# A change to a kernel

A Trainium2 kernel in Tile. Each change is traced through the code before it is run; then its result is given, and at the end why.

## The inputs

From the reference program:

~~~python
D_MODEL = 1024
BATCH = 1
SEQ = 512
DEPTH = 1
CHUNK = 64
QBLOCK = 128
SB_HEADS = 8
SB_HEAD_DIM = 64
SB_WIDTH = SB_HEADS * SB_HEAD_DIM
HG_HEADS = 8
HG_KDIM = 64
HG_VDIM = 64
HG_WIDTH = HG_HEADS * HG_KDIM
HG_VWIDTH = HG_HEADS * HG_VDIM
N_BRANCHES = 2
N_GROUPS = 4
EXPERTS_PER_GROUP = 4
N_EXPERTS = N_GROUPS * EXPERTS_PER_GROUP
TOP_K_INNER = 2
D_EXPERT = 512
IN_COLS = 3 * SB_WIDTH + 2 * HG_WIDTH + 2 * HG_VWIDTH + N_BRANCHES * D_MODEL
EPS = 1e-6
MEM_LEN = 256
RET_HEADS = 8
RET_DK = 64
RET_DV = 64
RET_CHUNK = 128
RET_WIDTH = RET_HEADS * RET_DV
RET_THETA_BASE = 10000.0
DIFF_HEADS = 4
DIFF_DQK = 64
DIFF_DV = 2 * DIFF_DQK
DIFF_WIDTH = DIFF_HEADS * DIFF_DV
Q_BLOCK = 128
MIX_WIDTH = RET_WIDTH + DIFF_WIDTH
RET_QK_COLS = RET_HEADS * RET_DK
DIFF_QK_COLS = DIFF_HEADS * 2 * DIFF_DQK
IN_SIZES = (RET_QK_COLS, RET_QK_COLS, RET_WIDTH, RET_WIDTH, DIFF_QK_COLS, DIFF_QK_COLS, DIFF_WIDTH)
XATTN_HEADS = 4
XATTN_DH = D_MODEL // XATTN_HEADS
def setup_inputs(seed=0):
    out = dict(first_inputs(seed))
    for name, value in second_inputs(seed + 1).items():
        if name != "x":
            out[name + "_2"] = value
    return out
def setup_inputs(seed=0):
    import zlib
    import numpy as np
    out = dict(_drawn_inputs(seed))
    spreads = {}
    factors = {'hg_norm_g': 3.816,
     'b_router_group': 3.286,
     'b_router_expert': 4.951,
     'diff_q_gain_2': 5.593,
     'diff_k_gain_2': 4.491,
     'diff_subln_2': 6.119,
     'group_scale_2': 4.301,
     'norm_x_2': 8.0,
     'norm_mem_2': 8.0,
     'xq_gain_2': 8.0,
     'xk_gain_2': 8.0,
     'norm_ffn_2': 13.956}
    for name, (base, spread) in spreads.items():
        noise = np.random.default_rng([zlib.crc32(name.encode()), seed]).standard_normal(out[name].shape)
        drawn = base * np.exp(spread * noise) if base else spread * noise
        out[name] = __import__('jax').numpy.asarray(drawn.astype(out[name].dtype))
    for name, factor in factors.items():
        out[name] = (out[name] * factor).astype(out[name].dtype)
    return out
~~~

## The kernel

This version passes the check below. Parts that the changes do not touch are left out, as marked.

~~~python
import math
from contextlib import ExitStack
import numpy as np
import concourse.bass as bass
import concourse.tile as tile
from concourse import mybir
F32 = mybir.dt.float32
F32R = mybir.dt.float32r
BF = mybir.dt.bfloat16
U8 = mybir.dt.uint8
I32 = mybir.dt.int32
AF = mybir.ActivationFunctionType
OP = mybir.AluOpType
AX = mybir.AxisListType.X
# ... lines 15 to 17 left out
S = 512
NT = 4
# ... lines 20 to 29 left out
def shape_constants():
    p = np.arange(128)[:, None]
    f = np.arange(128)[None, :]
    c = {}
    f32 = np.float32
    c["ident"] = (p == f).astype(f32)
    c["ones64"] = (p // 64 == f // 64).astype(f32)
    c["tri"] = (p >= f).astype(f32)
    c["strict"] = (p < f).astype(f32)
    c["neg_sb"] = np.where(p >= f, f32(NEG), f32(0))
    c["neg_df"] = np.where(f > p, f32(NEG), f32(0))
    c["slot"] = np.broadcast_to(f, (128, 128)).astype(f32)
    blk = np.broadcast_to(np.arange(4)[None, :, None], (128, 4, 1))
    pos = np.broadcast_to(p[:, :, None], (128, 4, 1))
    c["tok"] = np.concatenate([pos, blk, np.ones_like(blk)], 2).reshape(128, 12).astype(f32)
    c["spare"] = (S + p).astype(f32)
    c["eid"] = np.broadcast_to(np.arange(16)[None, :], (128, 16)).astype(f32)
    names = ["ident", "ones64", "tri", "strict", "neg_sb", "neg_df", "slot", "tok", "eid", "spare"]
# ... lines 48 to 51 left out
    small = np.ascontiguousarray(np.concatenate([c[n] for n in names], 1), dtype=f32)
    t = np.arange(S)
    seg = np.broadcast_to((t % 128 != 0)[None, :], (128, S)).astype(f32)
    u = np.arange(S)[None, :] - p
    rel = np.where(u >= 0, u, 1e9).astype(f32)
    half = 32
    inv = (f32(1.0) / (f32(10000.0) ** np.linspace(0.0, 1.0, half, dtype=f32))).astype(f32)
    ang = (t.astype(f32)[:, None] * inv[None, :]).astype(f32)
    cos = np.cos(ang).astype(f32).T
    sin = np.sin(ang).astype(f32).T
    ct = np.concatenate([cos, cos, cos, cos], 0)
    st = np.concatenate([-sin, sin, -sin, sin], 0)
    big = np.ascontiguousarray(np.concatenate([seg, rel, ct, st], 1), dtype=f32)
    masks = []
    for m in (1, 2, 4, 8, 16):
        masks.append((p // (2 * m) == np.arange(64)[None, :] // m) & (p % (2 * m) < m))
    lev = np.ascontiguousarray(np.concatenate(masks, 1), dtype=f32)
    return {"c_small": small, "c_big": big, "c_mask": lev}, off
# ... lines 70 to 72 left out
def body(tc, a, out):
    nc = tc.nc
    V, A, T, G = nc.vector, nc.scalar, nc.tensor, nc.gpsimd
    es = ExitStack()
    def pool(name, bufs, side=None, space=None, stack=None):
# ... lines 78 to 86 left out
                          reason="order")
    cp = pool("cp", 1)
    sp = pool("sp", 2)
    wp = pool("wp", 1)
    hp = pool("hp", 1)
    ps = pool("ps", 1, space=PSUM)
    dp = pool("dp", 1, space=DRAM)
    banks = [ExitStack(), None]
# ... lines 95 to 101 stand in the diff
        return ps.tile([128, 512], F32, name=name, tag=tag, bufs=2)
    def psum2():
        return banks[1][0].tile([128, 2, 512], F32, name="ps2", tag="at2", bufs=banks[1][2])
    def new_hT():
        return (hp.tile([128, 8, S], F32R, name="hTh"), hp.tile([128, 8, S], F32R, name="hTl"))
    x_in = a["x"][0]
    st1 = ExitStack()
    jp = pool("j1", 2, side="right", stack=st1)
# ... lines 110 to 112 left out
    def gain_row(n):
        g = sp.tile([128, D], F32, name="gain", bufs=1)
        nc.scalar.dma_start(g, bcast_row(a[n], D))
        return g
    xin = [jp.tile([128, D], F32, name="xin", bufs=4) for _ in range(NT)]
    g1 = sp.tile([128, D], F32, name="gain", bufs=1)
# ... lines 119 to 122 left out
    for t in range(1, NT):
        nc.sync.dma_start(xin[t], x_in[t * 128:(t + 1) * 128, :])
        if t > 1:
            raw0.append(wp.tile([128, 8, 128], F32, name="wraw", tag="wraw", bufs=3))
# ... lines 127 to 132 left out
    epsc = cp.tile([128, 1], F32, name="epsc")
    V.memset(epsc, EPS)
    onec = cp.tile([128, 1], F32, name="onec")
# ... lines 136 to 139 left out
    ident = cp.tile([128, 128], F32, name="ident")
    V.tensor_copy(ident, cs("ident"))
    CE = 1024
    def split(src, nk, ncol, raw=None, after=None, new=None, tags=(("whi", 4), ("wlo", 4))):
# ... lines 144 to 146 left out
            w = new(nk, ncol) if new else wp.tile([128, nk, ncol], F32, name="wraw", tag="wraw", bufs=3)
            nc.sync.dma_start(w, src)
        hi, lo = (wp.tile([128, nk, ncol], F32R, name=t, tag=t, bufs=n) for t, n in tags)
        i1 = A.copy(hi, w)
# ... lines 151 to 157 left out
    def load(w2, k0, nk, c0, ncol, after=None, new=None):
# ... lines 159 to 162 left out
    def mm3(o, lh, ll, rh, rl, first, last):
        T.matmul(o, lh, rh, start=first, stop=False)
        T.matmul(o, lh, rl, start=False, stop=False)
        T.matmul(o, ll, rh, start=False, stop=last)
    def ws(w2, nk, c0, ntile, x, n, evac, lead=0, raws=()):
# ... lines 168 to 170 left out
        for j in range(ntile):
# ... lines 172 to 177 left out
            cc = slice((j % per) * 128, (j % per) * 128 + 128)
            if j < lead:
                if j == 0:
                    firsts = []
                o = psum("mm")
                firsts.append((o, wh, wl, cc))
                if j == lead - 1:
                    for hf in range(2):
                        t0, t1 = hf * n // 2, (hf + 1) * n // 2
                        for o, wh, wl, cc in firsts:
                            for k in range(nk):
                                mm3(o[:, t0:t1], wh[:, k, cc], wl[:, k, cc], xh[k][:, t0:t1], xl[k][:, t0:t1],
# ... lines 190 to 193 left out
            o = psum("mm")
            for k in range(nk):
                mm3(o[:, :n], wh[:, k, cc], wl[:, k, cc], xh[k][:, :n], xl[k][:, :n], k == 0, k == nk - 1)
            evac(j, o[:, :n])
    def ts(w2, nk, c0, ntok, x, evac, by_token=True, tag="mm", after=None, korder=None, new=None):
        xh, xl = parts(x)
        kk = CE // 512
        ks = korder or list(range(0, nk, kk))
        def part(o, w, k0, t):
            wh, wl = w
            for k in range(kk):
                mm3(o, xh[k0 + k][:, t * 128:(t + 1) * 128], xl[k0 + k][:, t * 128:(t + 1) * 128],
                    wh[:, k, :], wl[:, k, :], k0 == ks[0] and k == 0, k0 == ks[-1] and k == kk - 1)
        if by_token:
            ch = [load(w2, k0, kk, c0, 512, after, new) for k0 in ks]
            for t in range(ntok):
                o = psum(tag)
# ... lines 211 to 213 left out
        else:
            o = [psum(tag[t] if isinstance(tag, list) else tag) for t in range(ntok)]
            for k0 in ks:
                w = load(w2, k0, kk, c0, 512, after, new)
# ... lines 218 to 221 left out
    def hilo(hi, lo, src):
        A.copy(hi, src)
        last_lo[:] = [V.tensor_sub(lo, src, hi.bitcast(F32))]
    last_lo = []
    def normed(xrow, g, p, pre=None):
        ss = sp.tile([128, 1], F32, name="ss", bufs=4)
        lr = sp.tile([128, 1], F32, name="lnr", bufs=4)
        q = sp.tile([128, 1], F32, name="rstd", bufs=4)
        j = p.tile([128, D], F32, name="hn", bufs=2)
        if pre is None:
            A.activation(j, xrow, AF.Square, accum_out=ss)
        else:
            A.activation(j[:, 512:], xrow[:, 512:], AF.Square, accum_out=ss)
        A.activation(lr, ss, AF.Ln, bias=epsc if pre is None else pre, scale=1.0 / D)
        A.activation(q, lr, AF.Exp, scale=-0.5)
        h = p.tile([128, D], F32, name="hn", bufs=2)
        for c in (0, 512):
            V.scalar_tensor_tensor(h[:, c:c + 512], xrow[:, c:c + 512], q, g[:, c:c + 512], op0=OP.mult, op1=OP.mult)
        return h
    def half_ss(xrow, p):
        ss = sp.tile([128, 1], F32, name="ss", bufs=4)
        j = p.tile([128, 512], F32, name="hj", bufs=1)
        A.activation(j, xrow[:, :512], AF.Square, accum_out=ss)
        pre = sp.tile([128, 1], F32, name="pre", bufs=4)
        V.tensor_scalar(pre, ss, 1.0 / D, EPS, op0=OP.mult, op1=OP.add)
        return pre
    def transposed(h, t, put, tag="tp"):
        for c0 in (0, 4):
            o = psum(tag).rearrange("p (c t) -> p c t", c=4)
            for c in range(4):
                T.transpose(o[:, c, :], h[:, (c0 + c) * 128:(c0 + c + 1) * 128], ident)
# ... lines 253 to 257 left out
    def rms_bcast(m, n, p, w=S, rbufs=2, name="rb"):
        q = p.tile([128, S], F32, name=name, bufs=rbufs)[:, :w]
        A.activation(q, m, AF.Ln, bias=epsc, scale=1.0 / n)
        A.activation(q, q, AF.Exp, scale=-0.5)
        return q
    def sums(tag, ones, *sq):
        w = sq[0].shape[1]
        m = psum2()[:, 0, :w] if tag == "at2" else psum(tag)[:, :w]
        for i, q in enumerate(sq):
            T.matmul(m, ones, q, start=(i == 0), stop=(i == len(sq) - 1))
        return m
# ... lines 269 to 271 left out
    ones64r = cp.tile([128, 128], F32R, name="ones64r")
    order(V.tensor_copy(ones64r, cs("ones64")), last_lo[0])
    ones64 = ones64r.bitcast(F32)
    eid = cp.tile([128, 16], F32, name="eid")
    order(V.tensor_copy(eid, cs("eid")), last_lo[0])
    spare = cp.tile([128, 1], F32, name="spare")
    order(V.tensor_copy(spare, cs("spare")), last_lo[0])
    rows = ip.tile([128, 128], F32, name="rows")
    G.memset(rows, 0.0)
# ... lines 281 to 292 left out
        r += 1
    pr = psum("tp")
    T.transpose(pr[:, :128], rows, ident)
    cols = cp.tile([128, 128], F32, name="cols")
    order(V.tensor_copy(cols, pr[:, :128]), last_lo[0])
    def col(n, i=0):
        return cols[:, RO[n] + i:RO[n] + i + 1]
    identb = cp.tile([128, 128], BF, name="identb")
    order(V.tensor_copy(identb, ident), last_lo[0])
    negsb = cp.tile([128, 128], BF, name="negsb")
    order(V.tensor_copy(negsb, cs("neg_sb")), last_lo[0])
    negdf = cp.tile([128, 128], F32, name="negdf")
    order(V.tensor_copy(negdf, cs("neg_df")), last_lo[0])
    strictb = cp.tile([128, 128], BF, name="strictb")
    order(V.tensor_copy(strictb, cs("strict")), last_lo[0])
    slotb = cp.tile([128, 128], BF, name="slotb")
    order(V.tensor_copy(slotb, cs("slot")), last_lo[0])
    tokb = cp.tile([128, NT, 3], BF, name="tokb")
    order(V.tensor_copy(tokb, cs("tok").rearrange("p (b c) -> p b c", c=3)), last_lo[0])
    onesb = cp.tile([128, 128], BF, name="onesb")
    G.memset(onesb, 1.0)
    tri = cp.tile([128, 128], F32R, name="tri")
    order(V.tensor_copy(tri, cs("tri")), last_lo[0])
    onesr = cp.tile([128, 128], F32R, name="onesr")
    order(V.tensor_copy(onesr, onesb), last_lo[0])
    onesf = onesr.bitcast(F32)
    lo_ = RO["hg_lb_logits"]
    l0, l1 = cols[:, lo_:lo_ + 4], cols[:, lo_ + 4:lo_ + 8]
    lbt = cp.tile([128, 5, 4], F32, name="lbt")
# ... lines 322 to 325 left out
    A.activation(lbt[:, 1:3, :], lbt[:, 1:3, :], AF.Exp)
    V.tensor_add(lmx, le0, le1)
    V.reciprocal(lmx, lmx)
    V.tensor_mul(lb, le0, lmx)
    V.tensor_scalar(oml, lb, -1.0, 1.0, op0=OP.mult, op1=OP.add)
# ... lines 331 to 335 left out
    ls = cp.tile([128, 2], F32, name="ls")
    V.reduce_sum(ls, lp, axis=AX)
    A.activation(ls, ls, AF.Exp)
    lam = cp.tile([128, 1], F32, name="lam")
    V.scalar_tensor_tensor(lam, ls[:, 0:1], 0.2, ls[:, 1:2], op0=OP.add, op1=OP.subtract)
    gdf = cp.tile([128, 4], F32, name="gdf")
    V.tensor_scalar(gdf, cols[:, RO["group_scale_2"] + 4:RO["group_scale_2"] + 8], col("diff_subln_2"), 1.0 - 0.2,
                    op0=OP.mult, op1=OP.mult)
    gq8 = cp.tile([128, 1], F32, name="gq8")
    V.tensor_scalar(gq8, col("diff_q_gain_2"), 0.125, None, op0=OP.mult)
    ini.close()
    st1.close()
    at = ExitStack()
    yp = pool("yp", 1, stack=at)
    yhg = [yp.tile([128, 4, S], F32R, name=f"yhg{i}") for i in range(2)]
    ysb = [yp.tile([128, 4, S], F32R, name=f"ysb{i}") for i in range(2)]
    slp = pool("slp", 1, stack=at)
    def slot(name):
        return slp.tile([128, S], F32, name=name, tag="sl", bufs=NSL)
    w_in = a["w_in"][0]
    hgst = ExitStack()
    hg = pool("hg", 1, side="right", stack=hgst)
    segf = hg.tile([128, S], F32, name="lf", bufs=1)
    nc.scalar.dma_start(segf, a["c_big"][:, 0:S])
    seg = hg.tile([128, S], BF, name="seg")
    V.tensor_copy(seg, segf)
    mk = hg.tile([128, 5, 8, 64], U8, name="mk")
    mf = hg.tile([128, S], F32, name="lf", bufs=1)[:, :320]
    nc.scalar.dma_start(mf, a["c_mask"])
    V.tensor_copy(mk, mf.rearrange("p (m f) -> p m f", f=64)[:, :, None, :].to_broadcast([128, 5, 8, 64]))
    hq, hk, hc, hv = {}, {}, {}, {}
    hgt = hg.tile([128, 4, S], F32, name="hgt")
    def ev_f(t, o):
        s = slot("hk")
        hk[t] = s
# ... lines 371 to 381 stand in the diff
        hv[t] = slot("hv")
        A.copy(hv[t], o)
    ws(w_in, 8, 2048, 4, hT, S, ev_f, lead=2, raws=raw0)
    ws(w_in, 8, 1536, 4, hT, S, ev_q)
    pre_le = ln_exp_tables()
    for t in range(4):
        lf = hg.tile([128, S], F32, name="lf", bufs=1)
        order(A.activation(lf, hk[t], AF.Ln), pre_le)
        hc[t] = slot("hc")
        V.tensor_tensor_scan(hc[t], seg, lf, 0.0, op0=OP.mult, op1=OP.add)
        V.tensor_scalar(hk[t], hk[t], -1.0, 1.0, op0=OP.mult, op1=OP.add)
    ts(w_in, 8, 2560, 4, hT, ev_i)
    ws(w_in, 8, 3072, 4, hT, S, ev_g)
# ... lines 395 to 403 stand in the diff
    def blocks(ap):
        return ap.rearrange("p (b t) -> p b t", b=4)
    turn = [0]
    def hgrn_pair(t):
# ... lines 408 to 419 stand in the diff
            K_, Q_ = KT[i], QT[i]
            ng = S // (2 * m)
            cv = halves(cum, m)
            e = hg.tile([128, S], F32, name="e", bufs=2)
            ev = halves(e, m)
            ref = cv[:, :, 0, m - 1:m].to_broadcast([128, ng, m])
            V.tensor_sub(ev[:, :, 1, :], cv[:, :, 1, :], ref)
            if m > 1:
                V.tensor_sub(ev[:, :, 0, :], ref, cv[:, :, 0, :])
                A.activation(e, e, AF.Exp)
                V.tensor_mul(halves(K_, m)[:, :, 0, :], halves(k, m)[:, :, 0, :], ev[:, :, 0, :])
# ... lines 431 to 453 stand in the diff
        e = hg.tile([128, S], F32, name="e", bufs=2)
        for b in range(3):
            cc = slice(b * 128, (b + 1) * 128)
            A.activation(e[:, cc], cum[:, cc], AF.Exp, scale=-1.0, bias=tot[b])
        V.tensor_mul(K_[:, 0:384], k[:, 0:384], e[:, 0:384])
        dec = hg.tile([128, 2, 1], F32, name="dec", bufs=2)
        A.activation(dec, blocks(cum)[:, 1:3, 127:128], AF.Exp)
# ... lines 461 to 475 stand in the diff
            for h in range(2):
                p_ = slice(64 * h, 64 * h + 64)
                if b == 0:
                    V.tensor_copy(st[p_, 0, p_], kv[p_, 0, p_])
                else:
                    V.scalar_tensor_tensor(st[p_, b, p_], st[p_, b - 1, p_], dec[p_, b - 1, :], kv[p_, b, p_],
                                           op0=OP.mult, op1=OP.add)
        o = psum("tp")
        for b in range(4):
            cc = slice(b * 128, (b + 1) * 128)
            if b:
                T.matmul(o[:, cc], st[:, b - 1, :], qd[:, (b - 1) * 128:b * 128], start=False, stop=False)
            for h in range(2):
                T.matmul(o[64 * h:64 * h + 64, cc], hv[b][:, (2 * t + h) * 64:(2 * t + h + 1) * 64], std[:, h, b, :],
# ... lines 490 to 496 stand in the diff
        hilo(yhg[0][:, t, :], yhg[1][:, t, :], y)
    for t in range(4):
        hgrn_pair(t)
    sq_, sk_, sv_ = {}, {}, {}
    def ev_sq(t0):
        def f(t, o):
            for h in range(2):
                q = slot("sq")
                sq_[2 * (t0 + t) + h] = q
                G.memset(q[64 - 64 * h:128 - 64 * h, :], 0.0)
                A.activation(q[64 * h:64 * h + 64, :], o[64 * h:64 * h + 64, :], AF.Copy, scale=0.125)
        return f
    def ev_sk(t0):
        def f(t, o):
            sk_[t0 + t] = slot("sk")
            last_sk[:] = [A.copy(sk_[t0 + t], o)]
        return f
    def ev_sv(t, o):
        sv_[t] = slot("sv")
        A.copy(sv_[t], o)
    last_sk = []
    ts(w_in, 8, 1024, 4, hT, ev_sv)
    for t in range(4):
        ws(w_in, 8, t * 128, 1, hT, S, ev_sq(t))
        ws(w_in, 8, 512 + t * 128, 1, hT, S, ev_sk(t))
    hgst.close()
    slp2 = pool("slp2", 1, stack=at)
    sbst = ExitStack()
    sb = pool("sb", 1, side="right", stack=sbst)
    COL = [0, 512, 896, 1152, 1280]
    last_exp = []
    def sb_head(h):
        t = h // 2
        z = sb.tile([128, 1280], F32, name="z", bufs=2)
        ph = sb.tile([128, 1280], F32R, name="ph", bufs=2)
        pl = sb.tile([128, 1280], F32R, name="pl", bufs=2)
        for j in range(4):
            n = S - 128 * j
            cc = slice(COL[j], COL[j + 1])
            o = psum("at")[:, :n]
            T.matmul(o, sk_[t][:, j * 128:(j + 1) * 128], sq_[h][:, j * 128:], start=True, stop=False)
            T.matmul(o[:, :128], identb, negsb, start=False, stop=True)
            V.tensor_copy(z[:, cc], o)
            e = sb.tile([128, S], F32, name="ea", bufs=3)[:, :n]
            A.activation(e, o, AF.Abs)
            A.activation(e, e, AF.Exp, scale=-1.0)
            A.activation(e, e, AF.Ln, bias=onec)
            V.scalar_tensor_tensor(e, z[:, cc], 0.0, e, op0=OP.max, op1=OP.add)
            hilo(ph[:, cc], pl[:, cc], e)
        y = psum("tp", name="ysbp")
        for j in range(4):
            n = S - 128 * j
            cc = slice(COL[j], COL[j + 1])
            o = psum("at")[:, :n]
            for i in range(j, 4):
                m = tri if i == j else onesr
                ci = slice(COL[i], COL[i + 1])
                oo = o[:, (i - j) * 128:]
                T.matmul(oo, m, ph[:, ci], start=(i == j), stop=False)
                T.matmul(oo, m, pl[:, ci], start=False, stop=(i == 3))
            w = sb.tile([128, S], F32, name="ea", bufs=3)[:, :n]
            V.tensor_sub(w, z[:, cc], o)
            last_exp[:] = [A.activation(w, w, AF.Exp)]
            T.matmul(y[64 * (h % 2):64 * (h % 2) + 64, 128 * j:], sv_[j][:, h * 64:(h + 1) * 64], w,
# ... lines 561 to 566 left out
    def ev_gate(key):
        def f(t, o):
            n = t + (8 if key == "h" else 0)
            gt[key, t] = slot("gt") if n not in GX else slp2.tile([128, S], F32, name="gt2", bufs=len(GX))
            order(A.copy(gt[key, t], o), last_sk[0])
# ... lines 572 to 609 left out
    at.close()
    def residual_product(w2, xT, p, then, tag="at", korder=None):
# ... lines 612 to 640 left out
            return wp.tile([128, nk, ncol], F32, name="wraw", tag="wraw", bufs=3)
# ... lines 642 to 648 left out
    G.memset(zz, 0.0)
# ... lines 650 to 658 left out
    def route_block(t, pre):
# ... lines 660 to 663 left out
        def put(c0, t_, o):
            A.copy(tT[:, c0:c0 + 4, :], o)
        transposed(h, t, put)
        pl_ = psum("at")
        for k in range(8):
            T.matmul(pl_[:20, :128], wr[:, k, :], tT[:, k, :], start=(k == 0), stop=(k == 7))
        lgT = rp.tile([20, 128], F32, name="lgT", bufs=2)
        V.tensor_scalar(lgT, pl_[:20, :128], br, None, op0=OP.add)
        pq = psum("at")
        T.transpose(pq[:, :20], lgT, ident[:20, :20])
# ... lines 674 to 679 left out
    def place(v):
        c = rt([NT, 4, 4])
        V.tensor_tensor(c, v[:, :, None, :].to_broadcast([128, NT, 4, 4]),
                        v[:, :, :, None].to_broadcast([128, NT, 4, 4]), op=OP.is_gt)
        for j in range(1, 4):
            V.tensor_tensor(c[:, :, j, :j], v[:, :, :j], v[:, :, j:j + 1].to_broadcast([128, NT, j]), op=OP.is_ge)
        r = rt([NT, 4])
        V.reduce_sum(r, c, axis=AX)
# ... lines 688 to 690 left out
    V.tensor_scalar(og, place(gl), 0.0, None, op0=OP.is_equal)
    em = rt([NT, 4, 4])
    V.tensor_mul(em, el.rearrange("p b (g j) -> p b g j", g=4), og[:, :, :, None].to_broadcast([128, NT, 4, 4]))
    ing = rt([NT, 4])
    V.reduce_sum(ing, em.rearrange("p b g j -> p b j g"), axis=AX)
    pl = place(ing)
    def of_group(q, o_):
        V.tensor_mul(q.rearrange("p b (g j) -> p b g j", g=4), og[:, :, :, None].to_broadcast([128, NT, 4, 4]),
                     o_[:, :, None, :].to_broadcast([128, NT, 4, 4]))
    both = rt([NT, 4])
    V.tensor_scalar(both, pl, 1.5, None, op0=OP.is_lt)
    oab = rk.tile([128, NT, 16], BF, name="oab")
    of_group(oab, both)
    pk = psum("at")
    for b in range(NT):
        for c in range(b):
            T.matmul(pk[:, b * 16:(b + 1) * 16], onesb, oab[:, c, :], start=(c == 0), stop=False)
        T.matmul(pk[:, b * 16:(b + 1) * 16], strictb, oab[:, b, :], start=(b == 0), stop=True)
    rank = pk[:, :64].rearrange("p (b e) -> p b e", b=NT)
    mrank = rt([NT, 16])
    V.scalar_tensor_tensor(mrank, rank, 1.0, oab, op0=OP.add, op1=OP.mult)
    V.tensor_scalar(mrank, mrank, -1.0, None, op0=OP.add)
    gm = rt([NT])
    V.reduce_max(gm, gl, axis=AX)
    gd = rt([NT, 4])
    V.tensor_sub(gd, gl, gm[:, :, None].to_broadcast([128, NT, 4]))
    A.activation(gd, gd, AF.Exp)
    wgrp = rt([NT])
    V.reduce_sum(wgrp, gd, axis=AX)
    oh, mm_ = [], []
    for i in range(2):
        o_ = rt([NT, 4])
        V.tensor_scalar(o_, pl, float(i), None, op0=OP.is_equal)
        oh.append(rt([NT, 16]))
# ... lines 725 to 728 left out
        V.reduce_sum(mm_[i], m_, axis=AX)
# ... lines 730 to 733 left out
    V.tensor_scalar(den, dd, 1.0, None, op0=OP.add)
# ... lines 735 to 777 left out
    V.tensor_scalar(nov, cnt, float(CAP), None, op0=OP.is_gt)
    for lim in range(2 * CAP, S, CAP):
        V.tensor_scalar(tmp, cnt, float(lim), None, op0=OP.is_gt)
        V.tensor_add(nov, nov, tmp)
    ovi = rt([16])
    V.tensor_tensor_scan(ovi, onesf[:, :16], nov, 0.0, op0=OP.mult, op1=OP.add)
# ... lines 784 to 790 left out
    def ev_k(t, o):
        A.copy(knT[:, t, :], o)
# ... lines 793 to 795 left out
        if t % 2:
            rb = rk.tile([128, 256], F32, name="krb", bufs=2)
            A.activation(rb, sums("tp", onesf, kraw[t - 1], q), AF.Ln, bias=epsc, scale=1.0 / 256)
            A.activation(rb, rb, AF.Exp, scale=-0.5)
            for i in range(2):
                kn = knT[:, t - 1 + i, :]
                V.scalar_tensor_tensor(kn, kn, col("xk_gain_2", i), rb, op0=OP.mult, op1=OP.mult)
    def ev_v(c0):
        def f(t, o):
            A.copy(mv[:, t, c0:c0 + 512], o)
# ... lines 806 to 811 left out
    def fetch(ix, i):
        G.indirect_dma_start(out=XG[:CAP, i, :], out_offset=None, in_=xn_d[:, :],
                             in_offset=bass.IndirectOffsetOnAxis(ap=ix, axis=0))
    def prep(j, i):
        xg = XG[:CAP, j, :]
        for c0 in (0, 4):
            o = psum("at")[:, :4 * CAP].rearrange("p (c t) -> p c t", c=4)
            for c in range(4):
                T.transpose(o[:, c, :], xg[:, (c0 + c) * 128:(c0 + c + 1) * 128], ident[:CAP, :CAP])
            hilo(XT[:, 2 * i, c0:c0 + 4, :], XT[:, 2 * i + 1, c0:c0 + 4, :], o)
    def expert(wsrc, ix, wcol, i, then=None):
# ... lines 823 to 826 left out
        for wn in ("w_exp_gate", "w_exp_up"):
            o = psum("mm")[:CAP, :]
# ... lines 829 to 832 left out
            gu.append(o)
# ... lines 834 to 838 left out
        last_silu[:] = [A.activation(act, gu[0], AF.Silu)]
# ... lines 840 to 842 left out
        def turn():
            o = psum("tp")[:, :4 * CAP].rearrange("p (c t) -> p c t", c=4)
            for c in range(4):
                T.transpose(o[:, c, :], act[:, c * 128:(c + 1) * 128], ident[:CAP, :CAP])
            hilo(ah, al, o)
        def down():
            oo = [psum("at")[:CAP, :] for _ in range(2)]
# ... lines 850 to 854 left out
            for c in range(2):
                A.activation(yo[:, c * 512:(c + 1) * 512], oo[c], AF.Copy, scale=wcol)
            G.indirect_dma_start(out=xa_d[:, :], out_offset=bass.IndirectOffsetOnAxis(ap=ix, axis=0),
# ... lines 858 to 887 left out
    def further_blocks():
        with tc.If(nb > 0):
            it = rk.tile([128, 1], F32, name="it")
            V.memset(it, 0.0)
            with tc.For_i(0, nb, 1):
                sel = rk.tile([128, 16], F32, name="sel")
                s2 = rk.tile([128, 16], F32, name="s2")
                V.tensor_scalar(sel, ovb, it, None, op0=OP.is_le)
                V.tensor_scalar(s2, ovi, it, None, op0=OP.is_gt)
                V.tensor_mul(sel, sel, s2)
                q3 = rk.tile([128, 3], F32, name="q3")
                V.tensor_mul(s2, sel, eid)
                V.reduce_sum(q3[:, 0:1], s2, axis=AX)
                V.tensor_mul(s2, sel, ovb)
                V.reduce_sum(q3[:, 1:2], s2, axis=AX)
                V.tensor_sub(q3[:, 1:2], it, q3[:, 1:2])
                V.tensor_scalar(q3[:, 1:2], q3[:, 1:2], float(CAP), float(CAP), op0=OP.mult, op1=OP.add)
                ms = rk.tile([128, NT, 16], F32, name="ms")
                V.tensor_mul(ms, mrank, sel[:, None, :].to_broadcast([128, NT, 16]))
                mb = rk.tile([128, NT], F32, name="mb")
                V.reduce_sum(mb, ms, axis=AX)
                V.tensor_scalar(mb, mb, q3[:, 1:2], None, op0=OP.subtract)
                two = rk.tile([128, NT, 6], F32, name="two")
                for c in range(6):
                    V.tensor_mul(ms, tw[:, :, :, c], sel[:, None, :].to_broadcast([128, NT, 16]))
                    V.reduce_sum(two[:, :, c], ms, axis=AX)
                twb = rk.tile([128, NT, 6], BF, name="twb")
                V.tensor_copy(twb, two)
                pi = psum("tp")[:CAP, :6]
                for b in range(NT):
                    eq = rk.tile([128, CAP], BF, name="eqs", bufs=8)
                    V.tensor_scalar(eq, slotb[:, :CAP], mb[:, b:b + 1], None, op0=OP.is_equal)
                    T.matmul(pi, eq, twb[:, b, :], start=(b == 0), stop=(b == NT - 1))
# ... lines 921 to 969 left out
        nc.gpsimd.dma_start(xv, xa_d[t * 128:(t + 1) * 128, :])
        x2 = normed(xv, gf, cb)
        nc.gpsimd.dma_start(x2_d[t * 128:(t + 1) * 128, :], x2)
        transposed(normed(x2, gn, cb), t, put_hT(hT))
    cst.close()
    est.close()
    mixp = ExitStack()
    mp = pool("mp", 1, stack=mixp)
    mx = ([None] * 8, [None] * 8)
    def slot2(name, dt=F32):
        return mp.tile([128, S], dt, name=name, tag="s2", bufs=15)
    tst = ExitStack()
    tb = pool("tb", 1, side="right", stack=tst)
    def tmp_(name, bufs):
        return tb.tile([128, S], F32, name=name, tag=name, bufs=bufs)
    four_banks("at1", 2)
    def pair_(name, bufs):
        return tb.tile([128, 2, S], F32, name=name, tag=name, bufs=bufs)
    w2 = a["w_in_2"][0]
    dqn, dkn, dvn = {}, {}, {}
    def sq_sums(tag, ones, o, name):
        q = tmp_(name, 1)
        A.activation(q, o, AF.Square)
        hl = [tb.tile([128, S], F32R, name=name + n, bufs=2 if name == "sq" else 1) for n in "hl"]
        hilo(*hl, q)
        return sums(tag, ones, *hl)
    def qk_norm(o):
        raw = tmp_("raw", 4)
        V.tensor_copy(raw, o)
        return raw, rms_bcast(sq_sums("tp", ones64r, o, "sq"), 64, tb)
    def ev_dq(c):
        def f(t, o):
            raw, rb = qk_norm(o)
            dqn[c + t] = slot2("dq")
            V.scalar_tensor_tensor(dqn[c + t], raw, gq8, rb, op0=OP.mult, op1=OP.mult)
        return f
    def ev_dk(c):
        def f(t, o):
            raw, rb = qk_norm(o)
            dkn[c + t] = slot2("dk")
            V.scalar_tensor_tensor(dkn[c + t], raw, col("diff_k_gain_2"), rb, op0=OP.mult, op1=OP.mult)
        return f
    def ev_dv(t, o):
        dvn[t] = slot2("dv")
        A.copy(dvn[t], o)
    def diff_head(h):
        oT = psum("tp")
        for i in range(4):
            n = 128 * (i + 1)
            o = psum2()
            for m in range(2):
                ms = slice(64 * m, 64 * m + 64)
                T.matmul(o[:, m, :n], dqn[h][ms, i * 128:(i + 1) * 128], dkn[h][ms, :n], start=True, stop=True)
            V.tensor_add(o[:, :, n - 128:n], o[:, :, n - 128:n], negdf[:, None, :].to_broadcast([128, 2, 128]))
            st = sp.tile([128, 2, 3], F32, name="dmx", bufs=4)
            V.reduce_max(st[:, :, 0], o[:, :, :n], axis=AX)
            V.tensor_scalar(st[:, :, 0], st[:, :, 0], -1.0, None, op0=OP.mult)
            pp = pair_("pp", 3)[:, :, :n]
            for m in range(2):
                A.activation(pp[:, m], o[:, m, :n], AF.Exp, bias=st[:, m, 0:1], accum_out=st[:, m, 1:2])
            V.reciprocal(st[:, :, 2], st[:, :, 1])
            V.tensor_scalar(pp[:, 1], pp[:, 1], st[:, 1, 2:3], lam, op0=OP.mult, op1=OP.mult)
            V.scalar_tensor_tensor(pp[:, 0], pp[:, 0], st[:, 0, 2:3], pp[:, 1], op0=OP.mult, op1=OP.subtract)
            pt = o[:, 0, :n]
            for j in range(i + 1):
                T.transpose(pt[:, j * 128:(j + 1) * 128], pp[:, 0, j * 128:(j + 1) * 128], ident)
            aT = tmp_("aT", 2)[:, :n]
            A.copy(aT, pt)
            for j in range(i + 1):
                T.matmul(oT[:, i * 128:(i + 1) * 128], dvn[j][:, h * 128:(h + 1) * 128], aT[:, j * 128:(j + 1) * 128],
                         start=(j == 0), stop=(j == i))
        rb = rms_bcast(sq_sums("at2", onesr, oT, "hsq"), 128, tb, rbufs=1, name="hrb")
        y = tmp_("hsq", 1)
        V.scalar_tensor_tensor(y, oT, gdf[:, h:h + 1], rb, op0=OP.mult, op1=OP.mult)
        for i in range(2):
            mx[i][4 + h] = mp.tile([128, S], F32R, name="mxd", tag="mxd", bufs=8)
        hilo(mx[0][4 + h], mx[1][4 + h], y)
    ts(w2, 8, 3072, 4, hT, ev_dv)
    for c in (0, 2):
        ws(w2, 8, 2048 + c * 128, 2, hT, S, ev_dq(c))
        ws(w2, 8, 2560 + c * 128, 2, hT, S, ev_dk(c))
        for h in (c, c + 1):
            diff_head(h)
    tabs = tb.tile([128, 3, S], F32, name="tabs")
    nc.scalar.dma_start(tabs, a["c_big"][:, S:4 * S].rearrange("p (i t) -> p i t", i=3))
    rel, ct, st_ = tabs[:, 0, :], tabs[:, 1, :], tabs[:, 2, :]
    rv, rq, rk_ = {}, {}, {}
    rg = {}
    def ev_rv(t, o):
        rv[t] = slot2("rv")
        A.copy(rv[t], o)
    def ev_rg(t, o):
        rg[t] = slot2("rg")
        A.copy(rg[t], o)
    def rotated(o, scale):
        raw = tmp_("raw", 4)
        A.activation(raw, o, AF.Copy, scale=scale)
        sw = tmp_("sw", 2)
# ... lines 1068 to 1073 left out
    def ev_rq(c):
        def f(t, o):
            raw, sw = rotated(o, 1.0)
            rq[c + t] = slot2("rq")
            V.tensor_add(rq[c + t], raw, sw)
        return f
    def ev_rk(c):
        def f(t, o):
            raw, sw = rotated(o, 0.125)
            rk_[c + t] = slot2("rk")
            V.tensor_add(rk_[c + t], raw, sw)
        return f
    def ret_pair(t):
        o = psum("tp")
        hs = [slice(64 * h, 64 * h + 64) for h in range(2)]
        dec = pair_("dec", 1)
        for h in range(2):
            A.activation(dec[:, h], rel, AF.Exp, scale=float(np.float32(math.log1p(-2.0 ** (-5.0 - 2 * t - h)))))
        for j in range(4):
            n = S - 128 * j
            p = psum2()[:, :, :n]
            for h in range(2):
                T.matmul(p[:, h], rk_[t][hs[h], j * 128:(j + 1) * 128], rq[t][hs[h], j * 128:], start=True, stop=True)
            w = pair_("pp", 3)[:, :, :n]
            V.tensor_mul(w, p, dec[:, :, :n])
            for h in range(2):
                T.matmul(o[hs[h], 128 * j:], rv[j][:, (2 * t + h) * 64:(2 * t + h + 1) * 64], w[:, h],
                         start=(j == 0), stop=(j == 3))
        rb = rms_bcast(sq_sums("at2", ones64r, o, "hsq"), 64, tb, rbufs=1, name="hrb")
        y = tmp_("hsq", 1)
        V.scalar_tensor_tensor(y, o, col("group_scale_2", t), rb, op0=OP.mult, op1=OP.mult)
        V.tensor_mul(y, y, rg[t])
        for i in range(2):
            mx[i][t] = slot2("mxr", F32R)
        hilo(mx[0][t], mx[1][t], y)
    ts(w2, 8, 1024, 4, hT, ev_rv)
    for c in (0, 2):
        ws(w2, 8, c * 128, 2, hT, S, ev_rq(c))
        ws(w2, 8, 512 + c * 128, 2, hT, S, ev_rk(c))
        if c == 0:
            ws(w2, 8, 1536, 4, hT, S, ev_rg)
            for t in range(4):
                A.activation(rg[t], rg[t], AF.Silu)
            ln_exp_tables()
        for t in (c, c + 1):
            ret_pair(t)
    tst.close()
    four_banks("at2")
    xp2 = ExitStack()
    xp = pool("xp2", 1, side="right", stack=xp2)
    xr = xp.tile([128, NT, D], F32, name="xr2")
    for t in range(NT):
        nc.gpsimd.dma_start(xr[:, t, :], x2_d[t * 128:(t + 1) * 128, :])
    def normed_product(w, xT, gname, korder=None):
        g = gain_row(gname)
        st = ExitStack()
        p = pool("nx", 1, side="right", stack=st)
        hT_ = new_hT()
        def then(t, pre):
            transposed(normed(xr[:, t, :], g, p, pre), t, put_hT(hT_))
        residual_product(w, xT, p, then, ["mm", "mm", "tp", "tp"], korder)
        st.close()
# ... lines 1136 to 1140 left out
    oT = (xa.tile([128, 8, S], F32R, name="xoh"), xa.tile([128, 8, S], F32R, name="xol"))
    qn = {}
    vh, vl = (xa.tile([128, 2, D], F32R, name=n) for n in ("vh", "vl"))
    def xtile(name, bufs, dt=F32):
        return xa.tile([128, S], dt, name=name, bufs=bufs)
    def ev_xq(t, o):
# ... lines 1147 to 1150 left out
        sh, sl = xtile("xsh", 2, F32R), xtile("xsl", 2, F32R)
        hilo(sh, sl, q)
        qn[t] = (raw, sh, sl)
        if t % 2:
            rb = rms_bcast(sums("tp", onesr, *qn[t - 1][1:], sh, sl), 256, xa, rbufs=1)
            for i in range(2):
                raw = qn[t - 1 + i][0]
                V.scalar_tensor_tensor(raw, raw, col("xq_gain_2", i), rb, op0=OP.mult, op1=OP.mult)
            x_head(t // 2)
    def x_head(h):
        pts = [psum("at") for _ in range(2)]
        for i2 in range(2):
            o = psum("at").rearrange("p (i m) -> p i m", i=2)
            for i in range(2):
                bb = slice((2 * i2 + i) * 128, (2 * i2 + i + 1) * 128)
                for c in range(2):
                    T.matmul(o[:, i, :], qn[2 * h + c][0][:, bb], knT[:, 2 * h + c, :], start=(c == 0), stop=(c == 1))
            mx_ = sp.tile([128, 2], F32, name="xmx", bufs=3)
            V.reduce_max(mx_, o, axis=AX)
            V.tensor_scalar(mx_, mx_, -1.0 / 16, None, op0=OP.mult)
            sm = sp.tile([128, 2], F32, name="xsm", bufs=3)
            p = xa.tile([128, 2, 256], F32, name="xp_", bufs=2)
            for i in range(2):
                A.activation(p[:, i, :], o[:, i, :], AF.Exp, bias=mx_[:, i:i + 1], scale=1.0 / 16,
                             accum_out=sm[:, i:i + 1])
            V.reciprocal(sm, sm)
            for i in range(2):
                b = 2 * i2 + i
                V.tensor_scalar(p[:, i, :], p[:, i, :], sm[:, i:i + 1], None, op0=OP.mult)
                for mb in range(2):
                    T.transpose(pts[mb][:, b * 128:(b + 1) * 128], p[:, i, mb * 128:(mb + 1) * 128], ident)
# ... lines 1182 to 1184 left out
        for mb in range(2):
            pT.append((xtile("xph", 2, F32R), xtile("xpl", 2, F32R)))
            hilo(*pT[-1], pts[mb])
        for c in range(2):
            o = psum("tp" if h < 3 else "at")
            cc = slice(h * 256 + c * 128, h * 256 + (c + 1) * 128)
            for mb in range(2):
                mm3(o, vh[:, mb, cc], vl[:, mb, cc], *pT[mb], mb == 0, mb == 1)
            hilo(oT[0][:, 2 * h + c, :], oT[1][:, 2 * h + c, :], o)
    ws(a["xq_2"][0], 8, 0, 8, hT, S, ev_xq, lead=2)
    hT = normed_product(a["xo_2"][0], oT, "norm_ffn_2")
# ... lines 1196 to 1201 left out
    def ev_fg(t, o):
        sg[t] = fp.tile([128, S], F32, name="fsg", bufs=1)
        A.activation(sg[t], o, AF.Silu)
# ... lines 1205 to 1221 left out
    ts(a["w_down_2"][0], NH, 0, 4, aT, ev_out(0), by_token=False, tag="at")
# ... lines 1223 to 1229 left out
def build(inputs):
# ... lines 1231 to 1233 left out
    for name, arr in list(inputs.items()) + list(CONSTS.items()):
        arr = np.ascontiguousarray(arr)
# ... lines 1236 to 1247 left out
~~~

## The check

Each version is built for the chip and then run in the instruction-level simulator with its race detector on. The run must end, and the outputs must be finite and agree with the reference within bounds. A version can fail by a data race, a semaphore race, a deadlock, NaN or inf, wrong values, a read of memory that it has not written, or a refusal by the build. The simulator fills memory that was never written with NaN and refuses most reads of bytes that still belong to an earlier tile. Tile gives a tile its slot at its first write; tiles of one tag take their slots in the order in which the code first writes them, while other ready work may be reordered; a deadlock over slots is found when the kernel is built.

## Change 1, to the kernel above

~~~diff
--- before.py
+++ after.py
@@ -95,7 +95,7 @@
     def four_banks(name, pairs=0):
         banks[0].close()
         banks[1] = (pool(name, 1, space=PSUM, stack=banks[0]), 4 - 2 * pairs, pairs)
-    four_banks("at0")
+    four_banks("at0", 2)
     def psum(tag, name="ps"):
         if tag == "at":
             return banks[1][0].tile([128, 512], F32, name=name, tag="at", bufs=banks[1][1])
@@ -371,11 +371,8 @@
         A.activation(s, o, AF.Sigmoid)
         V.tensor_scalar(s, s, oml[:, t:t + 1], lb[:, t:t + 1], op0=OP.mult, op1=OP.add)
     def ev_q(t, o):
-        for h in range(2):
-            q = slot("hq")
-            hq[2 * t + h] = q
-            G.memset(q[64 - 64 * h:128 - 64 * h, :], 0.0)
-            A.activation(q[64 * h:64 * h + 64, :], o[64 * h:64 * h + 64, :], AF.Silu)
+        hq[t] = slot("hq")
+        A.activation(hq[t], o, AF.Silu)
     def ev_g(t, o):
         A.copy(hgt[:, t, :], o)
     def ev_i(t, o):
@@ -395,9 +392,9 @@
     order(A.activation(hgt.rearrange("p t s -> p (t s)"), hgt.rearrange("p t s -> p (t s)"), AF.Silu), pre_le)
     ln_exp_tables()
     KT = [hg.tile([128, S], F32, name=f"KT{i}") for i in range(2)]
-    QT = [hg.tile([128, 2, 256], F32, name=f"QT{i}") for i in range(2)]
+    QT = [hg.tile([128, 256], F32, name=f"QT{i}") for i in range(2)]
     ST = [hg.tile([128, 3, 128], F32, name=f"ST{i}") for i in range(2)]
-    for z in KT + QT + ST:
+    for z in KT + ST:
         G.memset(z, 0.0)
     def halves(ap, m):
         return ap.rearrange("p (g h i) -> p g h i", h=2, i=m)
@@ -408,12 +405,14 @@
         std = hg.tile([128, 2, 4, 128], F32, name="std", bufs=2)
         cum, k = hc[t], hk[t]
         tot = [cum[:, b * 128 + 127:b * 128 + 128] for b in range(4)]
+        hs = [slice(64 * h, 64 * h + 64) for h in range(2)]
+        o = psum2().rearrange("p h (b t) -> p h b t", b=4)
+        for b in range(4):
+            cc = slice(b * 128, (b + 1) * 128)
+            for h in range(2):
+                T.matmul(o[:, h, b, :], k[hs[h], cc], hq[t][hs[h], cc], start=True, stop=True)
         for h in range(2):
-            o = blocks(psum("at"))
-            for b in range(4):
-                T.matmul(o[:, b, :], k[:, b * 128:(b + 1) * 128], hq[2 * t + h][:, b * 128:(b + 1) * 128],
-                         start=True, stop=True)
-            V.tensor_mul(std[:, h], o, ident[:, None, :].to_broadcast([128, 4, 128]))
+            V.tensor_mul(std[:, h], o[:, h], ident[:, None, :].to_broadcast([128, 4, 128]))
         for lev, m in enumerate((1, 2, 4, 8, 16, 32, 64)):
             i = turn[0] % 2
             turn[0] += 1
@@ -431,23 +430,20 @@
             else:
                 A.activation(ev[:, :, 1, :], ev[:, :, 1, :], AF.Exp)
                 V.tensor_copy(halves(K_, m)[:, :, 0, :], halves(k, m)[:, :, 0, :])
-            for h in range(2):
-                p_ = slice(64 * h, 64 * h + 64)
-                V.tensor_mul(Q_[p_, h, :].rearrange("p (g i) -> p g i", i=m),
-                             halves(hq[2 * t + h], m)[p_, :, 1, :], ev[p_, :, 1, :])
-            o = psum("at").rearrange("p (h t) -> p h t", h=2)
+            V.tensor_mul(Q_.rearrange("p (g i) -> p g i", i=m), halves(hq[t], m)[:, :, 1, :], ev[:, :, 1, :])
+            o = psum2()[:, :, :256]
             for b in range(4):
-                T.matmul(o[:, :, b * 64:(b + 1) * 64], K_[:, b * 128:(b + 1) * 128], Q_[:, :, b * 64:(b + 1) * 64],
-                         start=True, stop=True)
+                for h in range(2):
+                    T.matmul(o[:, h, b * 64:(b + 1) * 64], K_[hs[h], b * 128:(b + 1) * 128],
+                             Q_[hs[h], b * 64:(b + 1) * 64], start=True, stop=True)
             if m <= 16:
-                V.copy_predicated(halves(std.rearrange("p h b t -> p (h b t)"), m)[:, :, 1, :],
-                                  mk[:, lev].rearrange("p b (g i) -> p (b g) i", i=m),
-                                  o.rearrange("p h (g i) -> p (h g) i", i=m))
+                V.copy_predicated(std.rearrange("p h b (g two i) -> p h (b g) two i", two=2, i=m)[:, :, :, 1, :],
+                                  mk[:, lev].rearrange("p (h b) (g i) -> p h (b g) i", h=2, i=m),
+                                  o.rearrange("p h (g i) -> p h g i", i=m))
             else:
-                sv = std.rearrange("p h b t -> p (h b) t")
-                ob = o.rearrange("p h (b t) -> p (h b) t", b=4)
+                ob = o.rearrange("p h (b t) -> p h b t", b=4)
                 for s0 in range(0, 128, 2 * m):
-                    A.copy(sv[s0:s0 + m, :, s0 + m:s0 + 2 * m], ob[s0:s0 + m, :, s0 // 2:s0 // 2 + m])
+                    A.copy(std[s0:s0 + m, :, :, s0 + m:s0 + 2 * m], ob[s0:s0 + m, :, :, s0 // 2:s0 // 2 + m])
         i = turn[0] % 2
         turn[0] += 1
         K_, st = KT[i], ST[t % 2]
@@ -461,15 +457,14 @@
         e = hg.tile([128, S], F32, name="e", bufs=2)
         A.activation(e[:, 0:384], cum[:, 128:512], AF.Exp)
         qd = hg.tile([128, 384], F32, name="qd", bufs=1)
-        for h in range(2):
-            p_ = slice(64 * h, 64 * h + 64)
-            V.tensor_mul(qd[p_, :], hq[2 * t + h][p_, 128:512], e[p_, 0:384])
-        kp = psum("at")[:, 0:384]
+        V.tensor_mul(qd, hq[t][:, 128:512], e[:, 0:384])
+        kk = psum2()
+        kp = kk[:, 0, 0:384]
         for b in range(3):
             T.transpose(kp[:, b * 128:(b + 1) * 128], K_[:, b * 128:(b + 1) * 128], ident)
         kt = hg.tile([128, 384], F32, name="kt", bufs=1)
         A.copy(kt, kp)
-        kv = blocks(psum("at"))
+        kv = blocks(kk[:, 1, :])
         for b in range(3):
             T.matmul(kv[:, b, :], kt[:, b * 128:(b + 1) * 128], hv[b][:, t * 128:(t + 1) * 128], start=True, stop=True)
         for b in range(3):
@@ -490,7 +485,7 @@
                          start=(b == 0), stop=(b == 3))
         sq = hg.tile([128, S], F32, name="sq", bufs=1)
         A.activation(sq, o, AF.Square)
-        rb = rms_bcast(sums("at", ones64, sq), 64, hg, rbufs=1)
+        rb = rms_bcast(sums("at2", ones64, sq), 64, hg, rbufs=1)
         y = hg.tile([128, S], F32, name="sq", bufs=1)
         V.scalar_tensor_tensor(y, o, col("hg_norm_g", t), rb, op0=OP.mult, op1=OP.mult)
         V.tensor_mul(y, y, hgt[:, t, :])
~~~

### Trace

1. The hunks in order.
 - Hunk 1: `four_banks("at0", 2)`. The current pool now holds (pool, 4 - 2*2, 2), so tag "at" gets bufs 0 and tag "at2" gets bufs 2.
 - Hunk 2: `ev_q` writes one full [128, 512] slot `hq[t]` and drops the half memsets and half activations.
 - Hunk 3: `QT` shrinks from [128, 2, 256] to [128, 256] and loses its memset.
 - Hunk 4: the diagonal products go to a `psum2()` pair with 64-row operands.
 - Hunk 5: the level products use `psum2()`, with a new mask, output and data view for `copy_predicated`, and 4-D copies for m = 32 and 64.
 - Hunk 6: `qd` is one multiply; `kp` and `kv` share one pair `kk`.
 - Hunk 7: `sums("at2", ...)` replaces `sums("at", ...)`.

2. Hunk 2, readers of `hq`. `hq[t]` holds both heads of pair t, head h on partitions 64h to 64h+63. `A.activation(hq[t], o, AF.Silu)` writes all 128 partitions and 512 columns. The readers are `hq[t][hs[h], cc]`, `halves(hq[t], m)` and `hq[t][:, 128:512]`, all with t in 0..3. Every changed reader uses the new key, and no printed reader keeps `2 * t + h`. The "sl" tag now serves four "hq" tiles where it served eight, so live demand on NSL slots falls.

3. Hunk 4, contraction. Formerly `k[:, ...]` over 128 rows met a query whose other half was zero. Now `k[hs[h], cc]` against `hq[t][hs[h], cc]` contracts the 64 real rows. Both operands start at partition 0 or 64, a legal row position. The output for h = 0 is in bank 0 of the pair and for h = 1 in bank 1, each [128, 4, 128] fp32 = 2048 bytes.
 Can two row tiles collide in one bank? The Trainium skill's PSUM page states that different row tiles may not access one bank at the same time. Here head 0 always writes the first bank and head 1 the second, so the row tiles stay in separate banks. `start=True, stop=True` on disjoint columns leaves no open group to lose a partial sum.

4. Hunk 5, levels. For m = 1, `Q_` is viewed as 256 groups of 1 and the source is `[:, :, 1, :]` with g = 256: shapes match. For m = 16, g = 16 and 16*16 = 256. For m = 64, g = 4 and 4*64 = 256. Each level therefore writes all 256 columns of `Q_` on all 128 partitions before the matmuls, so its missing memset exposes nothing.
 `K_` has its first halves written and its second halves zeroed or left from an earlier state step. Columns b*128 to b*128+127 of `K_` become output partitions. The mask `p % (2*m) < m`, or the row slice `s0:s0 + m`, takes only the first halves, so leftover rows are discarded.

5. Views of `copy_predicated`. At m = 1 the output is [128, 2, 256, 1]: b has stride 128 and g (64 of them) stride 2, which merge because 64*2 = 128. The mask `mk[:, lev]` is [128, 8, 64], giving [128, 2, 4*64, 1]. The data is `o[:, :, :256]`, head stride 512, giving [128, 2, 256, 1]. At m = 16 all are [128, 2, 16, 16]. The mask is equal for all eight blocks, so the (h b) order is right. Each view has three free dimensions.

6. Copies. For m = 32, s0 = 0 and 64: the target `std[0:32, :, :, 32:64]` and source `ob[0:32, :, :, 0:32]` are both [32, 2, 4, 32]; for s0 = 64 the source columns are 32:64, the second group. For m = 64, the target is columns 64:128 and the source 0:64. These agree with the old flattened form.

7. Hunk 6. `kp` takes bank 0 of `kk`, columns 0 to 383; `kv` takes bank 1. Transposes fill 3*128 columns before `A.copy(kt, kp)`, and `kv[:, b, :]` is written for b = 0..2, the only blocks read. Both are inside one tile, whose accesses Tile tracks; nothing is circular, since `kv` waits for `kt`, which waits for `kp`.

8. Hunk 7. `sums` takes `psum2()[:, 0, :w]` when tag is "at2", and the matmul fills those 512 columns. Inside `hgrn_pair` no request for "at" remains in the printed text.

9. Hunk 1, bank count. Tags "mm" and "tp" have bufs=2 each through `ps.tile(..., bufs=2)`: 4 banks. "at2" has 2 slots of 2*512*4 = 4096 bytes, 2 banks each: 4 banks. The total is 8 of 8. Who asks for "at" before the pool is replaced?

10. After the HGRN pairs come `ts(..., ev_sv)` and `ws` calls on "mm", then `hgst.close()`, `slp2`, `sb` and the definition of `sb_head`, with no `four_banks` printed. `sb_head(0)`, j = 0, executes `o = psum("at")[:, :n]`, that is `banks[1][0].tile([128, 512], F32, ..., tag="at", bufs=banks[1][1])` with `banks[1][1]` = 0. A matmul with `negsb` follows, so the tile needs a slot. With zero slots there is none for its first write. If 0 were taken as the pool's default of 1, the demand would be 8 + 1 = 9 banks, over the 8 per partition. Neither reading can place the tile.

11. Could an unseen line switch pools first? The lines around 561 to 566 and 572 to 609 are left out. The printed switches are "at0", "at1" (before the differential heads) and "at2", a consecutive series. Before the change "at0" already gave four "at" banks, so the old code had no use for another switch there. The diff adds none. Further requests lie in the same span: `pl_ = psum("at")` in `route_block`, `pk = psum("at")`, and `psum("at")` in `prep` and `down`, all before `four_banks("at1", 2)`.

12. Weighing. The HGRN rewrite itself traces clean in shapes, banks and initialisation. The fault is the bank budget: "at" has no slots while `sb_head` and later code still use it. It is met while the kernel is built, on every schedule, before any value is computed. A refusal for lack of PSUM space or slots is expected; the same lack reported as a slot deadlock is the nearest alternative. Only an unseen pool switch would lead to a pass.

Verdict before the run: the build refuses it (chance of passing: 7 in 100).

### Result

The version deadlocked.

~~~text
DeadlockException: Deadlock detected!
Tile gain_3670 (needed by I-3671, InstDMACopy from kernel.py::115) is waiting for a slot of tag 'gain' (without tag= or offset=, a tile's tag is its name) of pool 'sp' (bufs=1); all of that tag's slots are held by gain_3606.
Tile ps_2010 (needed by I-2011, InstMatmult from kernel.py::532) is waiting for a slot of tag 'at' of pool 'at0'.
Tile gt_3088 (needed by I-3089, InstTensorCopy from kernel.py::566) is waiting for a slot of tag 'sl' of pool 'slp' (bufs=21); all of that tag's slots are held by gt_2758, gt_2791, gt_2824, gt_2857, gt_2890, sk_1788, sk_1858, sk_1928, sk_1998, sq_1751, sq_1754, sq_1821, sq_1824, sq_1891, sq_1894, sq_1961, sq_1964, sv_1637, sv_1664, sv_1691, sv_1718.
Tile ps_3129 (needed by I-3130, InstMatmult from kernel.py::164) is waiting for a slot of tag 'mm' of pool 'ps' (bufs=2); all of that tag's slots are held by ps_3063, ps_3096.
Tile whi_3292 (needed by I-3294, InstTensorCopy from kernel.py::150) is waiting for a slot of tag 'whi' (without tag= or offset=, a tile's tag is its name) of pool 'wp' (bufs=4); all of that tag's slots are held by whi_3125, whi_3158, whi_3191, whi_3224.
Tile wraw_3402 (needed by I-3403, InstDMACopy from kernel.py::148) is waiting for a slot of tag 'wraw' (without tag= or offset=, a tile's tag is its name) of pool 'wp' (bufs=3); all of that tag's slots are held by wraw_3290, wraw_3326, wraw_3366.
If the tiles on a line above must be live at the same time, raise bufs= for their tag or give some of them another tag.
  line 1240, in kernel: nc, arrays = build(inputs)
  line 1235, in build: with tile.TileContext(nc) as tc:
~~~

## Trying a fix

Step 10 found it: ps_2010, from line 532 in sb_head, waits for tag 'at' of pool 'at0', with no holder listed because its bufs is 4 - 2 * 2 = 0. The repair must restore plain banks after the HGRN pairs and before sb_head; the pairs still need two "at2" slots.

~~~diff
--- before.py
+++ after.py
@@ -516,4 +516,5 @@
         ws(w_in, 8, 512 + t * 128, 1, hT, S, ev_sk(t))
     hgst.close()
+    four_banks("at3")
     slp2 = pool("slp2", 1, stack=at)
     sbst = ExitStack()
~~~

The new pool gives "at" four slots from sb_head until four_banks("at1", 2), as before the change. The HGRN pool closes first, so the total stays 4 + 4 = 8 banks, and no printed psum2() call falls in that span. The other waits in the message likely follow from the blocked tile. The risk is a fault in the rewritten views or 64-row products that the build had hidden; their traced shapes agree, so a pass is likely. Chance of passing: 86 in 100.

The patched version passed the check.

The run confirms that four "at" slots from `sb_head` on end the deadlock; the patched version was not run on a chip. The patch cures the fault and gives up no part of the change. Two claims are wrong. "The HGRN pool closes first" does not keep the 8 banks: `banks[0].close()` does. "Must" and "need two" say more than the run shows: `4 - 2 * pairs` with one pair leaves two "at" slots and one "at2" slot. No run tried that split, and whether two "at" slots serve the later code rests on left-out lines. The try also rests on left-out lines for the absence of a `psum2()` call in the span; the pass supports it, since `four_banks("at3")` gives "at2" no slot.

## Why change 1 failed

The check's own text and `bufs=banks[1][1]` decide the case: a tile takes its slot at its first write, so a tile whose tag has zero slots can never be written, and that is a deadlock over slots found at build. Before the change `four_banks("at0")` protected these lines, since with `pairs=0` it gave "at" four slots until the next switch.

On a chip. The build stops while the instructions are being ordered, so no program exists and nothing reaches a chip.

The trace in hindsight. Steps 9 to 11 reached the real line and its `bufs=banks[1][1]` = 0. The error is in step 12. Step 10 rightly ended with "Neither reading can place the tile" but left the reading open, and step 12 then forecast "A refusal for lack of PSUM space or slots", ranking a slot deadlock second.

The code passes 0 explicitly, so the reading with a default of 1 and 9 banks had nothing behind it. With zero slots the pools still fit in 8 banks, so no space sum fails. The check states that "a deadlock over slots is found when the kernel is built". That pointed to a slot deadlock before the run.

The patched version passed with the HGRN rewrite in place, which bears out the conclusion of step 12 that the rewrite is clean for the check. Step 4 is imprecise on one point that does not bear on the result: the second halves of `K_` can also hold values from earlier levels, since `KT` alternates between levels and an earlier level with a smaller m may have written those columns. Its conclusion stands, because only the rows of the first halves are taken.

To carry over. When a change re-divides a shared PSUM pool between tags, compute each tag's slot count and list every request made until the next re-division. A tag left with zero slots whose tiles are still written is a slot deadlock at build, even where the pools fit in the space.
